# A change to a kernel

A Trainium2 kernel in Tile. Each change is traced through the code before it is run; then its result is given, and at the end why.

## The inputs

From the reference program:

~~~python
D_MODEL = 1024
BATCH = 1
SEQ = 128
DEPTH = 2
DEC_BATCH = 1
DEC_SEQ = 512
PAST_LEN = 128
GRID_W = 64
QK_DIM = 64
V_DIM = 2 * QK_DIM
N_HEADS = D_MODEL // (2 * QK_DIM)
FOURIER_GROUPS = 4
FOURIER_WIDTH = D_MODEL // 2
FOURIER_GROUP_DIM = FOURIER_WIDTH // FOURIER_GROUPS
QK_WIDTH = N_HEADS * 2 * QK_DIM
V_WIDTH = N_HEADS * V_DIM
GATE_WIDTH = 2 * D_MODEL
IN_WIDTH = FOURIER_WIDTH + 2 * QK_WIDTH + V_WIDTH + GATE_WIDTH
D_FF = ((8 * D_MODEL // 3 + 127) // 128) * 128
CONV_W = 3
Q_BLOCK = 128
ROPE_BASE = 10000.0
EPS = 1e-6
N_MOD = 6
kernel_name = 'diff_fnet_prefix_dit_step'
_drawn_inputs = setup_inputs
def setup_inputs(seed: int = 0) -> dict:
    key = jax.random.key(seed)
    ks = jax.random.split(key, 24)
    f32 = jnp.float32
    nrm = lambda k, s: jax.random.normal(k, s, dtype=f32)
    D = D_MODEL
    return {
        'x_prompt': nrm(ks[0], (BATCH, SEQ, D)),
        'x_sample': nrm(ks[1], (DEC_BATCH, DEC_SEQ, D)),
        'c': nrm(ks[2], (DEC_BATCH, D)),
        'cache_k': nrm(ks[3], (DEC_BATCH, DEPTH, PAST_LEN, N_HEADS, 2, QK_DIM)),
        'cache_v': nrm(ks[4], (DEC_BATCH, DEPTH, PAST_LEN, N_HEADS, V_DIM)),
        'c_ctx': nrm(ks[5], (D,)),
        'norm1_g': 1.0 + 0.02 * nrm(ks[6], (DEPTH, D)),
        'norm2_g': 1.0 + 0.02 * nrm(ks[7], (DEPTH, D)),
        'final_g': 1.0 + 0.02 * nrm(ks[8], (D,)),
        'w_ada': 0.5 * D ** -0.5 * nrm(ks[9], (DEPTH, D, N_MOD * D)),
        'b_ada': 0.01 * nrm(ks[10], (DEPTH, N_MOD * D)),
        'w_in': D ** -0.5 * nrm(ks[11], (DEPTH, D, IN_WIDTH)),
        'w_fourier': FOURIER_WIDTH ** -0.5 * nrm(ks[12], (DEPTH, FOURIER_WIDTH, D)),
        'lam_params': 0.1 * nrm(ks[13], (DEPTH, 4, QK_DIM)),
        'subln_g': 1.0 + 0.02 * nrm(ks[14], (DEPTH, V_DIM)),
        'w_attn': V_WIDTH ** -0.5 * nrm(ks[15], (DEPTH, V_WIDTH, D)),
        'w_o': D ** -0.5 * nrm(ks[16], (DEPTH, D, D)),
        'w_up': D ** -0.5 * nrm(ks[17], (DEPTH, D, 2 * D_FF)),
        'conv_w': CONV_W ** -0.5 * nrm(ks[18], (DEPTH, CONV_W, 2 * D_FF)),
        'conv_b': 0.01 * nrm(ks[19], (DEPTH, 2 * D_FF)),
        'w_down': D_FF ** -0.5 * nrm(ks[20], (DEPTH, D_FF, D)),
    }
def setup_inputs(seed=0):
    import zlib
    import numpy as np
    out = dict(_drawn_inputs(seed))
    spreads = {}
    factors = {'norm1_g': 2.895,
     'norm2_g': 6.352,
     'final_g': 8.683,
     'b_ada': 3.68,
     'lam_params': 8.0,
     'subln_g': 8.0,
     'conv_b': 8.0,
     'cache_k': 8.0,
     'cache_v': 8.0}
    for name, (base, spread) in spreads.items():
        noise = np.random.default_rng([zlib.crc32(name.encode()), seed]).standard_normal(out[name].shape)
        drawn = base * np.exp(spread * noise) if base else spread * noise
        out[name] = __import__('jax').numpy.asarray(drawn.astype(out[name].dtype))
    for name, factor in factors.items():
        out[name] = (out[name] * factor).astype(out[name].dtype)
    return out
~~~

## The kernel

This version passes the check below. Parts that the changes do not touch are left out, as marked.

~~~python
import math
from collections import deque
from contextlib import ExitStack
import numpy as np
import concourse.bass as bass
import concourse.tile as tile
from concourse import mybir
F32 = mybir.dt.float32
F32R = mybir.dt.float32r
AF = mybir.ActivationFunctionType
ALU = mybir.AluOpType
AX = mybir.AxisListType
PSUM = bass.MemoryType.PSUM
# ... lines 14 to 22 left out
SHUF = [(i + 16) % 32 for i in range(32)]
PSO = (192, 512)
NSLOT = 53
FF_ROUNDS = ((0, 8), (8, 8), (16, 6))
def make_tables():
# ... lines 28 to 37 left out
    cos = np.zeros((128, 512))
    sin = np.zeros((128, 512))
    for p in range(128):
# ... lines 41 to 44 left out
        cos[p] = np.cos(ang)
        sin[p] = np.sin(ang) * (-1.0 if i < 16 else 1.0)
    j = np.arange(128)
    w = 2 * np.pi * np.outer(j, j) / 128.0
    cj, sj = np.cos(w), np.sin(w)
    c128, s128 = np.cos(w) / 128.0, -np.sin(w) / 128.0
    s = np.arange(128)[:, None]
    u = np.arange(256)[None, :]
    ce = np.cos(2 * np.pi * s * u / 256.0) / 256.0
    co = np.cos(2 * np.pi * s * (2 * u + 1) / 512.0) / 256.0
    se = -np.sin(2 * np.pi * s * u / 256.0) / 256.0
    se[0] = 0.0
    so = -np.sin(2 * np.pi * s * (2 * u + 1) / 512.0) / 256.0
    so[0] = -np.where(np.arange(256) % 2 == 0, 1.0, -1.0) / 256.0
    small = np.concatenate([ident, sel], axis=1).astype(np.float32)
    big = np.concatenate([cos, sin, cj, sj, c128, s128, ce, co, se, so], axis=1).astype(np.float32)
    return small, big
class Kern:
    def __init__(self, tc, st, I, O):
        self.tc, self.nc, self.I, self.O = tc, tc.nc, I, O
# ... lines 65 to 72 stand in the diff
        self.big = mk("c_big", [128, 2560])
        self.ident = self.small[:, 0:128]
        self.sel = self.small[:, 128:130]
        b = self.big
        self.cos, self.sin = b[:, 0:512], b[:, 512:1024]
# ... lines 78 to 86 left out
        self.nlam = [mk(f"c_lam{l}", [128, 1]) for l in range(DEPTH)]
# ... lines 88 to 90 left out
        self.wl = [mk(f"w_l{i}", [128, 2048], F32R) for i in range(2)]
        self.sl = st.enter_context(tc.tile_pool(name="slots", bufs=1))
        self.free = deque(range(NSLOT))
# ... lines 94 to 99 stand in the diff
        self.loaded = 0
        self.cur = 0
        self.wseq = [i for i in range(self.n) if self.plan[i][2] == "w"]
        self.wpos = {i: j for j, i in enumerate(self.wseq)}
        self.split_q = deque()
        self.split_next = 0
        self.split_wait = False
# ... lines 107 to 112 stand in the diff
        self.low = min(self.low, len(self.free))
        t = self.sl.tile([128, TOK], dt, tag=f"slot{i}", name=f"slot{i}")
        self.slot_of[id(t)] = (i, t)
        return t
    def give(self, *slots):
        self.free.extend(self.slot_of.pop(id(t))[0] for t in slots)
    def split(self, src):
        nc = self.nc
        H, L = self.alloc(F32R), self.alloc(F32R)
        nc.scalar.copy(out=H, in_=src)
# ... lines 123 to 133 stand in the diff
        return self.sm.tile([128, n], F32, tag=name, name=name)
    def mid(self, name, n=128):
# ... lines 136 to 144 stand in the diff
        def cols(w, l, r0, kt, pieces):
            out, off = [], 0
            for c0, n in pieces:
                out.append((w[l, r0:r0 + kt * 128, c0:c0 + n].rearrange("(k p) n -> p k n", p=128), off, n))
                off += n
            return out, kt, off
# ... lines 151 to 158 left out
        def ada_next():
            if adaq:
                plan.append(adaq.popleft())
# ... lines 162 to 164 left out
        while adaq:
# ... lines 166 to 215 left out
    def pump_loads(self):
        while self.loaded < self.n and (self.loaded < 2 or self.done[self.loaded - 2]):
            i = self.loaded
            label, (pieces, kt, cols), kind = self.plan[i]
            dst = self.raw[i % 2][:, 0:kt * cols].rearrange("p (k n) -> p k n", n=cols)
            for src, off, n in pieces:
                self.nc.sync.dma_start(out=dst[:, :, off:off + n], in_=src)
# ... lines 223 to 226 left out
    def queue_split(self, j):
# ... lines 228 to 230 left out
        _, (_, kt, cols), _ = self.plan[i]
        n = kt * cols
        raw, h, lo = self.raw[i % 2], self.wh[j % 2], self.wl[j % 2]
        nc = self.nc
        for a in range(0, n, 512):
            b = min(n, a + 512)
            def fh(a=a, b=b):
                self.hcount += 1
                if self.hcount % 2:
                    nc.scalar.copy(out=h[:, a:b], in_=raw[:, a:b])
                else:
                    nc.gpsimd.tensor_scalar(out=h[:, a:b], in0=raw[:, a:b], scalar1=1.0, scalar2=0.0,
                                            op0=ALU.mult, op1=ALU.add)
            def fl(a=a, b=b, last=b == n):
                nc.vector.tensor_sub(out=lo[:, a:b], in0=raw[:, a:b], in1=h[:, a:b].bitcast(F32))
                if last:
                    self.finish_raw(i)
            self.split_q.append(fh)
            self.split_q.append(fl)
    def begin(self, *label):
# ... lines 251 to 253 left out
        _, (_, kt, cols), kind = self.plan[i]
        assert self.loaded > i
        if kind == "ada":
# ... lines 257 to 261 left out
        elif self.split_wait and self.pending == j:
            self.queue_split(j)
            self.split_wait = False
        while self.split_q:
            self.split_q.popleft()()
# ... lines 267 to 270 left out
        view = lambda t: t[:, 0:kt * cols].rearrange("p (k n) -> p k n", n=cols)
        return view(self.wh[j % 2]), view(self.wl[j % 2])
    def tick(self):
# ... lines 274 to 287 stand in the diff
            for c in chunks:
                o = ps[:, PSO[c]:PSO[c] + 320]
                t0 = 320 * c
                nc.tensor.matmul(out=o, lhsT=wh, rhs=xh[:, t0:t0 + 320], start=first, stop=False)
                nc.tensor.matmul(out=o, lhsT=wh, rhs=xl[:, t0:t0 + 320], start=False, stop=False)
            for c in chunks:
                o = ps[:, PSO[c]:PSO[c] + 320]
                t0 = 320 * c
                nc.tensor.matmul(out=o, lhsT=wl, rhs=xh[:, t0:t0 + 320], start=False, stop=last)
            self.tick()
            yield 0.41 * len(chunks)
    def vtile(self, o, W, X, t):
        nc = self.nc
        H, L = W
        for k in range(8):
            xh = X[k][0][:, 128 * t:128 * t + 128]
            xl = X[k][1][:, 128 * t:128 * t + 128]
# ... lines 305 to 307 left out
            if k % 2:
                self.tick()
                yield 0.66
    def ada_next(self):
        nc = self.nc
        if self.plan[self.cur][2] != "ada":
# ... lines 314 to 320 stand in the diff
        self.finish_raw(i)
        s = self.alloc()
        nc.scalar.copy(out=s[:, 0:512], in_=ps[:, 0:512])
        self.tick()
        yield 0.92
        for j in range(4):
            nc.tensor.matmul(out=ps[:, 512 + 2 * j:514 + 2 * j], lhsT=s[:, 128 * j:128 * j + 128], rhs=self.sel)
        self.give(s)
        mods = self.mods[l][:, 4 * cb:4 * cb + 4, :]
        bcol = self.vec[4][:, 48 * l + 4 * cb:48 * l + 4 * cb + 4]
# ... lines 331 to 338 stand in the diff
        i = 1 if n == 0 else 4
        g = self.vec[2 * l][:, 88 + 8 * n:96 + 8 * n]
        self.nc.vector.scalar_tensor_tensor(
            out=self.amul[l][n], in0=self.mods[l][:, 8 * i:8 * i + 8, :], scalar=1.0,
            in1=g.rearrange("p (m o) -> p m o", o=1).to_broadcast([128, 8, 2]), op0=ALU.add, op1=ALU.mult,
# ... lines 344 to 347 left out
    def square_acc(self, m, t0, t1):
        nc = self.nc
        if m == 0:
            nc.scalar.activation(out=self.acc[:, t0:t1], in_=self.x[m][:, t0:t1], func=AF.Square)
        else:
            s = self.alloc()
            nc.scalar.activation(out=s[:, t0:t1], in_=self.x[m][:, t0:t1], func=AF.Square)
            nc.vector.tensor_add(out=self.acc[:, t0:t1], in0=self.acc[:, t0:t1], in1=s[:, t0:t1])
            self.give(s)
    def rstd_cols(self, ps, c0, starts):
        nc = self.nc
        n = len(starts)
        for i, t in enumerate(starts):
            nc.tensor.matmul(out=ps[:, c0 + i:c0 + i + 1], lhsT=self.acc[:, t:t + 128], rhs=self.one)
        ms, rs = self.tiny("ms", 4), self.tiny("rs", 4)
        nc.vector.tensor_scalar(out=ms[:, 0:n], in0=ps[:, c0:c0 + n], scalar1=1.0 / D, scalar2=EPS, op0=ALU.mult, op1=ALU.add)
        nc.gpsimd.tensor_tensor(out=rs[:, 0:n], in0=ms[:, 0:n], in1=self.mh[:, 0:n], op=ALU.pow)
        return rs
    def rstd_rows(self, ps, c, rs):
        nc = self.nc
        for i, off in enumerate((0, 128, 192)):
            nc.tensor.matmul(out=ps[:, PSO[c] + off:PSO[c] + off + 128], lhsT=rs[:, i:i + 1].to_broadcast([128, 128]), rhs=self.ident)
    def hn_chunk(self, l, n, c, ps, hn):
# ... lines 371 to 373 left out
        R = ps[:, PSO[c]:PSO[c] + 320]
        def one(k):
            H, L = hn[k]
            tmp = self.alloc()
            nc.vector.tensor_mul(out=tmp[:, t0:t0 + 320], in0=self.x[k][:, t0:t0 + 320], in1=R)
            for a, b, s in segs:
                A, B = self.amul[l][n][:, k, s:s + 1], self.mod(l, 0 if n == 0 else 3, k, s)
                nc.scalar.activation(out=H[:, a:b], in_=tmp[:, a:b], func=AF.Identity, scale=A, bias=B)
                nc.gpsimd.tensor_scalar(out=tmp[:, a:b], in0=tmp[:, a:b], scalar1=A, scalar2=B, op0=ALU.mult, op1=ALU.add)
            nc.vector.tensor_sub(out=L[:, t0:t0 + 320], in0=tmp[:, t0:t0 + 320], in1=H[:, t0:t0 + 320].bitcast(F32))
            self.give(tmp)
        return [lambda k=k: one(k) for k in range(8)]
    def cache_load(self, l, h):
        ck = self.mid("ck")
        self.nc.sync.dma_start(out=ck, in_=self.I["cache_k"][0, l, :, h].rearrange("p m d -> p (m d)"))
        return ck
# ... lines 390 to 414 stand in the diff
            nc.gpsimd.tensor_scalar(out=KD[m][a:b], in0=kr[a:b], scalar1=1.0, scalar2=0.0, op0=ALU.mult, op1=ALU.add)
            nc.scalar.copy(out=KD[m][c:d], in_=kr[a:b])
        def lo(m):
            a, b = (0, 64) if m == 0 else (64, 128)
# ... lines 419 to 434 stand in the diff
                nc.scalar.activation(out=S[m][a:b, 0:512], in_=qr[a:b, 128:640], func=AF.Copy, scale=0.125)
        def lo(m):
            a, b = (0, 64) if m == 0 else (64, 128)
            c, d = (64, 128) if m == 0 else (0, 64)
            nc.vector.scalar_tensor_tensor(out=S[m][c:d, 0:512], in0=qr[a:b, 128:640], scalar=0.125,
# ... lines 440 to 458 stand in the diff
        v = [self.alloc(), self.alloc()]
        vp = self.mid("vp", 256)
# ... lines 461 to 463 left out
    def v_epi(self, l, p, ps, col, t, n):
        nc = self.nc
        v, vp = self.v[p]
        if t == 0:
            nc.scalar.copy(out=vp, in_=ps[:, col:col + 256])
            nc.sync.dma_start(out=self.O["state_v"][0, l, :, 2 * p:2 * p + 2].rearrange("t h d -> t (h d)"), in_=vp)
            col, t, n = col + 256, 1, n - 1
        if n:
            src = ps[:, col:col + 256 * n].rearrange("p (t h d) -> p t h d", h=2, d=128)
            for e in range(2):
                nc.scalar.copy(out=v[e][:, 128 * t:128 * (t + n)].rearrange("p (t d) -> p t d", d=128), in_=src[:, :, e, :])
# ... lines 475 to 488 stand in the diff
    def unit(self, l, h, qt):
        nc = self.nc
        hd = self.head[h]
        v, vp = self.v[h // 2]
        st = {}
        def soft(m, s_ap, n):
            nc.vector.tensor_reduce(out=st["nm"][:, m:m + 1], in_=s_ap, axis=AX.X, op=ALU.max, negate=True)
            p = st["p"][m]
# ... lines 497 to 541 stand in the diff
                nc.tensor.transpose(t[:, 896:1024], hd["pr"][:, 128:256], self.ident)
            for j in range(n):
                nc.tensor.transpose(t[:, 128 * j:128 * j + 128], pd[:, 128 * j:128 * j + 128], self.ident)
            if qt is None:
                sk = self.mid("sk")
                nc.scalar.copy(out=sk, in_=t[:, 896:1024])
                nc.sync.dma_start(out=self.O["state_k"][0, l, :, h].rearrange("t m d -> t (m d)"), in_=sk)
            self.give(pd)
            pt = st["pt"] = self.alloc()
            nc.scalar.copy(out=pt[:, 0:128 * n], in_=t[:, 0:128 * n])
        def V():
            t, pt = st["t"], st["pt"]
            n = 1 if qt is None else 5
            o = t[:, 640:768]
            for j in range(n):
                rhs = vp[:, 128 * (h % 2):128 * (h % 2) + 128] if qt is None else v[h % 2][:, 128 * j:128 * j + 128]
                nc.tensor.matmul(out=o, lhsT=pt[:, 128 * j:128 * j + 128], rhs=rhs, start=j == 0, stop=j == n - 1)
            self.give(pt)
            if qt == 3 and h % 2:
# ... lines 561 to 577 stand in the diff
        for g in range(4):
            f, ab, fo = self.f[g], self.alloc(), self.alloc()
            a, b = ab[:, 0:256], ab[:, 256:512]
            nc.vector.tensor_add(out=a, in0=f[:, 128:384], in1=f[:, 384:640])
            nc.vector.tensor_sub(out=b, in0=f[:, 128:384], in1=f[:, 384:640])
            yield
            for i, (src, op) in enumerate(((a, ALU.add), (b, ALU.subtract), (a, ALU.subtract), (b, ALU.add))):
                nc.vector.tensor_tensor(out=fo[:, 128 * i + 1:128 * i + 128], in0=src[:, 1:128], in1=src[:, 255:128:-1], op=op)
                z = 128 if i == 3 else 0
                nc.gpsimd.tensor_copy(out=fo[:, 128 * i:128 * i + 1], in_=src[:, z:z + 1])
                if i == 1:
                    yield
# ... lines 590 to 596 stand in the diff
            nc.tensor.matmul(out=s[:, 512:768], lhsT=f[:, 0:128], rhs=self.csj)
            nc.tensor.matmul(out=s[:, 768:769], lhsT=self.csj[:, 0:128], rhs=fa[:, g:g + 1])
            self.give(fo)
            X, xp, pm = self.alloc(), self.mid("xp", 256), self.tiny("pm", 2)
            nc.scalar.copy(out=X[:, 0:512], in_=s[:, 0:512])
            nc.vector.tensor_copy(out=xp, in_=s[:, 512:768])
            for i, sc in enumerate((1.0 / 256, -1.0 / 256)):
# ... lines 604 to 610 stand in the diff
                    nc.tensor.matmul(out=t[:, 256 * par:256 * par + 256], lhsT=X[:, 128 * i:128 * i + 128], rhs=self.ttab[i],
                                     start=e == 0, stop=e == 1)
            nc.tensor.matmul(out=t[:, 512:640], lhsT=xp[:, 0:128], rhs=self.c128, start=True, stop=False)
            nc.tensor.matmul(out=t[:, 512:640], lhsT=xp[:, 128:256], rhs=self.s128, start=False, stop=True)
            self.give(X)
# ... lines 616 to 618 left out
            nc.scalar.activation(out=fr[:, 130:640:4], in_=t[:, 1:256:2], func=AF.Identity, bias=pm[:, 1:2])
            nc.vector.tensor_copy(out=fr[:, 0:128], in_=t[:, 512:640])
            yield
# ... lines 622 to 636 stand in the diff
        yield from self.ada_next()
    def merge(self, l):
        nc = self.nc
# ... lines 640 to 645 left out
        for i in range(2):
            W = self.begin("wf", l, i)
            for e in range(4):
                m = 4 * i + e
                ps = self.psq()
                if todo:
                    self.later(lambda h=todo.popleft(): osplit(h))
                for _ in self.proj(ps, W, 128 * e, self.fr, 4):
                    pass
                self.later(lambda m=m, ps=ps: nc.vector.tensor_mul(out=self.gate[0][m], in0=self.gate[0][m], in1=ps[:, 192:832]))
        self.flush()
        for pr in self.fr:
            self.give(*pr)
# ... lines 659 to 666 left out
        for i in range(4):
            W = self.begin("wa", l, i)
            for e in range(2):
                m = 2 * i + e
                ps = self.psq()
                for _ in self.proj(ps, W, 128 * e, oX, 8):
                    pass
                self.later(*zops(m, ps))
        self.flush()
        for pr in oX:
            self.give(*pr)
        return Z
    def x_update(self, l, gi, m, ps, t0, t1):
        nc = self.nc
        x = self.x[m]
        for a, b, s in ((0, 128, 0), (128, 640, 1)):
            a, b = max(a, t0), min(b, t1)
            if a < b:
                nc.vector.scalar_tensor_tensor(out=x[:, a:b], in0=ps[:, 192 + a:192 + b], scalar=self.mod(l, gi, m, s),
                                               in1=x[:, a:b], op0=ALU.mult, op1=ALU.add)
    def run(self, gen):
        for _ in gen:
            pass
    def skewed(self, l, gi, label, X, kt, after_a, final=False):
        tiles = []
        self.hold = True
        for i in (2, 3):
            W = self.begin(*label, i)
            for e in range(2):
                ps = self.psq()
                tiles.append((2 * i + e, ps, W, 128 * e))
                self.run(self.proj(ps, W, 128 * e, X, kt, (0,)))
                def epi(m=2 * i + e, ps=ps):
                    self.x_update(l, gi, m, ps, 0, 320)
                    self.square_acc(m, 0, 320)
                    if final:
                        self.final_scale(m, 0, 320)
                self.later(epi)
        self.flush()
        hooks = after_a(tiles[3][1])
        for n, (m, ps, W, c0) in enumerate(tiles):
            self.run(self.proj(ps, W, c0, X, kt, (1,)))
            self.flush()
            self.x_update(l, gi, m, ps, 320, 640)
# ... lines 711 to 717 left out
    def norm_hooks(self, l, n, hn):
        def make(c):
            def hooks(ps):
                st = {}
                t0 = 320 * c
                def h0():
                    st["rs"] = self.rstd_cols(ps, 0 if c == 0 else 832, [t0, t0 + 128, t0 + 192])
                    if c:
                        self.give(self.acc)
                def h1():
                    self.rstd_rows(ps, c, st["rs"])
                    self.later(*self.hn_chunk(l, n, c, ps, hn))
# ... lines 730 to 732 left out
    def w_o(self, l, Z, hn):
        self.acc = self.alloc()
        for i in range(2):
            W = self.begin("wo", l, i)
            for e in range(2):
                m = 2 * i + e
                ps = self.psq()
                self.run(self.proj(ps, W, 128 * e, Z, 8))
                def epi(m=m, ps=ps):
                    self.x_update(l, 2, m, ps, 0, 640)
                    self.square_acc(m, 0, 640)
                self.later(epi)
        self.flush()
        mk = self.norm_hooks(l, 1, hn)
        self.skewed(l, 2, ("wo", l), Z, 8, mk(0))
        for pr in Z:
            self.give(*pr)
        return mk(1)
    def conv_ops(self, l, m, ps, y):
        nc = self.nc
        w0, w1, w2, cb = (f(m) for f in self.conv_cols(l))
        def tap(sh, w):
            def f():
                for a, b in ((128, 640), (0, 128)):
                    o0, o1, i0, i1 = (a + 1, b, a, b - 1) if sh < 0 else (a, b - 1, a + 1, b)
                    nc.vector.scalar_tensor_tensor(out=y[:, o0:o1], in0=ps[:, 192 + i0:192 + i1], scalar=w, in1=y[:, o0:o1],
                                                   op0=ALU.mult, op1=ALU.add)
            return f
        return [
            lambda: nc.scalar.activation(out=y, in_=ps[:, 192:832], func=AF.Identity, scale=w1, bias=cb),
            tap(-1, w0), tap(1, w2),
        ]
    def ff_ops(self, l, m, ps, yv):
        nc = self.nc
        yg = self.alloc()
# ... lines 768 to 772 left out
    def up(self, l, j, hn):
        yv = []
        for g in range(2):
            W = self.begin("up", l, g, j)
# ... lines 777 to 789 left out
    def up_first(self, l, hn, hooks_b):
        tiles, yv = [], []
        self.flush()
        st = {}
        self.hold = True
        tiles = [(g, e, self.psq()) for g in range(2) for e in range(2)]
        W = [None, None]
        for n, (g, e, ps) in enumerate(tiles):
# ... lines 798 to 805 left out
        for n, (g, e, ps) in enumerate(tiles):
# ... lines 807 to 810 left out
    def down(self, l, r):
        m0, n = FF_ROUNDS[r]
        self.flush()
        X = [self.ff[m0 + k] for k in range(n)]
        for i in range(4):
            W = self.begin("dn", l, r, i)
# ... lines 817 to 821 left out
        for pr in X:
            self.give(*pr)
    def down_last(self, l, after_a, final):
        m0, n = FF_ROUNDS[2]
        self.flush()
        X = [self.ff[m0 + k] for k in range(n)]
        self.acc = self.alloc()
        for i in range(2):
            W = self.begin("dn", l, 2, i)
            for e in range(2):
                m = 2 * i + e
                ps = self.psq()
                self.run(self.proj(ps, W, 128 * e, X, n))
                def epi(m=m, ps=ps):
                    self.x_update(l, 5, m, ps, 0, 640)
                    self.square_acc(m, 0, 640)
                    if final:
                        self.final_scale(m, 0, 640)
                self.later(epi)
        self.flush()
        self.skewed(l, 5, ("dn", l, 2), X, n, after_a, final)
        for pr in X:
            self.give(*pr)
    def final_scale(self, m, t0, t1):
        g = self.vec[4][:, 96 + m:97 + m]
        self.nc.gpsimd.tensor_scalar(out=self.x[m][:, t0:t1], in0=self.x[m][:, t0:t1], scalar1=g, scalar2=0.0, op0=ALU.mult, op1=ALU.add)
    def put_tokens(self, ps_of, rs, tiles):
        nc = self.nc
        for n, t in enumerate(tiles):
            ps = ps_of()
            dst = self.O["y_prompt"][0] if t == 0 else self.O["y_sample"][0, 128 * (t - 1):128 * t]
            for half in range(2):
# ... lines 854 to 856 left out
                s = self.alloc()
                if half:
                    nc.vector.tensor_scalar(out=s[:, 0:512], in0=ps[:, 512:1024], scalar1=rs[:, n:n + 1], scalar2=None, op0=ALU.mult)
                else:
                    nc.scalar.activation(out=s[:, 0:512], in_=ps[:, 0:512], func=AF.Copy, scale=rs[:, n:n + 1])
                nc.sync.dma_start(out=dst[:, 512 * half:512 * half + 512], in_=s[:, 0:512])
                self.give(s)
    def prologue(self):
        nc, I = self.nc, self.I
# ... lines 866 to 869 left out
        rows = [self.alloc() for _ in range(5)]
        for r in rows:
            nc.vector.memset(r[:, 0:128], 0.0)
        def ld(r, p0, src):
            nc.scalar.dma_start(out=rows[r][p0:p0 + src.shape[0], 0:128], in_=src)
# ... lines 875 to 880 left out
        self.x = [self.alloc() for _ in range(8)]
        xin = {}
        for t in range(5):
            src = I["x_prompt"][0] if t == 0 else I["x_sample"][0, 128 * (t - 1):128 * t]
            for half in range(2):
                s = xin[t, half] = self.alloc()
                nc.sync.dma_start(out=s[:, 0:512], in_=src[:, 512 * half:512 * half + 512])
# ... lines 888 to 898 left out
        for l in range(DEPTH):
            s = self.alloc()
            nc.scalar.dma_start(out=s[:, 0:256], in_=I["lam_params"][l].rearrange("a d -> (a d)").partition_broadcast(128))
            lams.append(s)
        ps = self.psq()
# ... lines 904 to 908 left out
        self.acc = self.alloc()
        for m in range(8):
            ps = self.psq()
# ... lines 912 to 916 left out
        ps = self.ps("s")
# ... lines 918 to 922 left out
        for l in range(DEPTH):
# ... lines 924 to 927 left out
            e = self.tiny("lam_e", 2)
            nc.vector.tensor_reduce(out=e, in_=s[:, 256:384].rearrange("p (a d) -> p a d", d=64), axis=AX.X, op=ALU.add)
            nc.scalar.activation(out=e, in_=e, func=AF.Exp)
            nc.vector.tensor_sub(out=self.nlam[l], in0=e[:, 1:2], in1=e[:, 0:1])
            nc.vector.tensor_scalar(out=self.nlam[l], in0=self.nlam[l], scalar1=-li, scalar2=None, op0=ALU.add)
            nc.vector.tensor_scalar(out=self.gsub[l], in0=self.vec[2 * l][:, 104:105], scalar1=1.0 - li, scalar2=None, op0=ALU.mult)
            self.give(s)
        for _ in range(8):
            self.run(self.ada_next())
        self.finish_a(0, 0)
    def layer_start(self, l, hn, hooks_b):
        nc = self.nc
        self.flush()
        self.psi = 0
        W = self.begin("kq", l, 0)
        pk, pq, pv, pt = self.psq(), self.psq(), self.psq(), self.psq()
        self.k_start(pk, l, 0)
        h = hooks_b(pt)
        self.run(self.proj(pk, W, 0, hn, 8, (0,)))
        h[0]()
        self.run(self.proj(pq, W, 128, hn, 8, (0,)))
        h[1]()
        self.hold = True
        V = self.begin("v", l, 0)
        self.v_alloc(l, 0)
        for t in range(2):
            self.run(self.vtile(pv[:, 256 * t:256 * t + 256], V, hn, t))
# ... lines 955 to 965 stand in the diff
        self.run(self.vtile(pt[:, 0:256], V, hn, 4))
        self.v_epi(l, 0, pt, 0, 4, 1)
    def layer(self, l, hn, hooks_b):
        self.head, self.v = {}, {}
# ... lines 970 to 975 stand in the diff
        def gen_for(h):
            if h % 2 and h < 7:
                yield from vgen[0]
            if h < 7:
                yield from self.kq_job(l, h + 1, hn)
                if h % 2 == 0 and h < 6:
                    vgen[0] = self.v_job(l, h // 2 + 1, hn)
                    for c in vgen[0]:
                        if c is None:
                            break
                        yield c
            else:
                self.f = [None] * 4
                for i in range(2):
                    yield from self.f_job(l, i, hn)
# ... lines 991 to 994 left out
        for h in range(8):
            self.flush()
# ... lines 997 to 1003 stand in the diff
                while spent < total * k / nsteps:
                    c = next(gen, None)
# ... lines 1006 to 1021 stand in the diff
                fill()
                pend.append((T, V, O))
            for _ in gen:
                pass
        self.flush()
        self.in_attn = False
        pend.pop(0)[2]()
        T, V, O = pend.pop()
        T()
        self.fr = [None] * 4
        self.gate = [[None] * 8, [None] * 8]
        def gates():
            for i in range(4):
                for g in range(2):
                    yield from self.gate_job(l, g, i, hn)
        G = gates()
        def some(c):
            while c > 0:
                x = next(G, None)
                if x is None:
# ... lines 1042 to 1044 left out
        V()
        some(2.4)
        O()
        for _ in self.fourier(l):
            some(1.6)
        some(1e9)
        self.flush()
        for pr in hn:
            self.give(*pr)
        self.finish_a(l, 1)
        Z = self.merge(l)
        hn2 = [(self.alloc(F32R), self.alloc(F32R)) for _ in range(8)]
# ... lines 1057 to 1067 left out
        for pr in hn2:
            self.give(*pr)
        if l + 1 < DEPTH:
            hn = [(self.alloc(F32R), self.alloc(F32R)) for _ in range(8)]
# ... lines 1072 to 1077 left out
    def all(self):
        self.in_attn = False
        self.fa = self.sm.tile([128, 4], F32, tag="fa", name="fa")
        self.prologue()
        hn = [(self.alloc(F32R), self.alloc(F32R)) for _ in range(8)]
        mk = self.norm_hooks(0, 0, hn)
        ps = self.ps("s")
        for f in mk(0)(ps):
            f()
        self.flush()
# ... lines 1088 to 1091 left out
        ps = self.psq()
        rs = self.rstd_cols(ps, 0, [0, 128])
        self.put_tokens(self.psq, rs, [0, 1])
        rs = self.rstd_cols(ps, 8, [256, 384, 512])
        self.put_tokens(self.psq, rs, [2, 3, 4])
def build(tc, I, O):
    with ExitStack() as st:
        k = Kern(tc, st, I, O)
# ... lines 1100 to 1102 left out
_INS = ["x_prompt", "x_sample", "c", "cache_k", "cache_v", "c_ctx", "norm1_g", "norm2_g", "final_g", "w_ada", "b_ada", "w_in",
        "w_fourier", "lam_params", "subln_g", "w_attn", "w_o", "w_up", "conv_w", "conv_b", "w_down"]
_OUTS = [("y_prompt", (1, 128, 1024)), ("y_sample", (1, 512, 1024)), ("state_k", (1, 2, 128, 8, 2, 64)), ("state_v", (1, 2, 128, 8, 128))]
def kernel(**inputs):
    import concourse.bacc as _bacc
    from concourse.bass_utils import run_bass_kernel_spmd as _run
    nc = _bacc.Bacc("TRN2", target_bir_lowering=False, num_devices=1)
    small, big = make_tables()
    src = {n: np.ascontiguousarray(inputs[n]) for n in _INS}
    src["t_small"], src["t_big"] = small, big
    arrays, I, O = {}, {}, {}
    for n, a in src.items():
        arrays[f"in_{n}"] = a
        I[n] = nc.dram_tensor(f"in_{n}", a.shape, mybir.dt.from_np(a.dtype), kind="ExternalInput").ap()
    for n, shape in _OUTS:
        O[n] = nc.dram_tensor(f"out_{n}", shape, F32, kind="ExternalOutput").ap()
    with tile.TileContext(nc) as tc:
        build(tc, I, O)
    r = _run(nc, [arrays], core_ids=[0])
    return tuple(r.results[0][f"out_{n}"] for n, _ in _OUTS)
~~~

## The check

Each version is built for the chip and then run in the instruction-level simulator with its race detector on. The run must end, and the outputs must be finite and agree with the reference within bounds. A version can fail by a data race, a semaphore race, a deadlock, NaN or inf, wrong values, a read of memory that it has not written, or a refusal by the build. The simulator fills memory that was never written with NaN and refuses most reads of bytes that still belong to an earlier tile. Tile gives a tile its slot at its first write; tiles of one tag take their slots in the order in which the code first writes them, while other ready work may be reordered; a deadlock over slots is found when the kernel is built.

## Change 1, to the kernel above

~~~diff
--- before.py
+++ after.py
@@ -65,8 +65,8 @@
         cp = st.enter_context(tc.tile_pool(name="const", bufs=1))
         self.sm = st.enter_context(tc.tile_pool(name="small", bufs=3))
         self.md = st.enter_context(tc.tile_pool(name="mid", bufs=2))
-        self.p_d = st.enter_context(tc.tile_pool(name="psd", bufs=2, space=PSUM))
-        self.p_s = st.enter_context(tc.tile_pool(name="pss", bufs=1, space=PSUM))
+        self.p_d = st.enter_context(tc.tile_pool(name="psd", bufs=1, space=PSUM))
+        self.p_s = st.enter_context(tc.tile_pool(name="pss", bufs=2, space=PSUM))
         self.p_t = st.enter_context(tc.tile_pool(name="pst", bufs=1, space=PSUM))
         mk = lambda name, shape, dt=F32: cp.tile(shape, dt, name=name)
         self.small = mk("c_small", [128, 130])
@@ -94,6 +94,9 @@
         self.slot_of = {}
         self.low = NSLOT
         self.q = deque()
+        self.pushed = self.popped = 0
+        self.psum_mark = self.s_mark = 0
+        self.turn = 0
         self.plan = self.make_plan()
         self.n = len(self.plan)
         self.done = [False] * self.n
@@ -107,6 +110,7 @@
         self.hold = False
         self.pending = 0
         self.hcount = 0
+        self.gi = 0
         self.psi = 0
     def alloc(self, dt=F32):
         i = self.free.popleft()
@@ -123,11 +127,17 @@
         nc.vector.tensor_sub(out=L, in0=src, in1=H.bitcast(F32))
         self.give(src)
         return H, L
-    def ps(self, kind):
+    def ps(self, kind, soft=False):
+        if not soft:
+            if kind == "s":
+                self.need(self.s_mark)
+                self.s_mark = self.pushed
+            else:
+                self.flush()
         pool = {"d": self.p_d, "s": self.p_s, "t": self.p_t}[kind]
         return pool.tile([128, 1024], F32, tag=kind, name="ps_" + kind)
     def psq(self):
-        k = "ddst"[self.psi % 4]
+        k = "dsst"[self.psi % 4]
         self.psi += 1
         return self.ps(k)
     def tiny(self, name, n=1):
@@ -136,9 +146,17 @@
         return self.md.tile([128, n], F32, tag=name, name=name)
     def later(self, *fs):
         self.q.extend(fs)
+        self.pushed += len(fs)
+        return self.pushed
+    def pop(self):
+        self.popped += 1
+        self.q.popleft()()
+    def need(self, mark):
+        while self.popped < mark:
+            self.pop()
     def flush(self):
         while self.q:
-            self.q.popleft()()
+            self.pop()
     def make_plan(self):
         I = self.I
         plan = []
@@ -274,14 +292,20 @@
         if self.split_wait and not self.hold and self.loaded > self.wseq[self.pending]:
             self.queue_split(self.pending)
             self.split_wait = False
-        if self.split_q:
-            self.split_q.popleft()()
-        if self.q:
-            self.q.popleft()()
-    def proj(self, ps, W, c0, X, kt, chunks=(0, 1), korder=None):
+        for _ in range(1 if self.in_attn else 2):
+            self.turn += 1
+            if self.split_q and (self.turn % 2 or not self.q):
+                self.split_q.popleft()()
+            elif self.q:
+                self.pop()
+    def proj(self, ps, W, c0, X, kt, chunks=(0, 1)):
+        if self.in_attn and len(chunks) == 2:
+            for c in chunks:
+                yield from self.proj(ps, W, c0, X, kt, (c,))
+            return
         nc = self.nc
         H, L = W
-        for n, k in enumerate(korder or range(kt)):
+        for n, k in enumerate(range(kt)):
             first, last = n == 0, n == kt - 1
             xh, xl = X[k][0], X[k][1]
             wh, wl = H[:, k, c0:c0 + 128], L[:, k, c0:c0 + 128]
@@ -314,7 +338,7 @@
             return
         _, l, cb, r = self.plan[self.cur][0]
         i, raw = self.begin("ada", l, cb, r)
-        ps = self.psa()
+        ps = self.dps()
         for j in range(4):
             nc.tensor.matmul(out=ps[32 * j:32 * j + 32, 0:512], lhsT=self.cs[:, 4 * r + j, :], rhs=raw[:, j, :],
                              tile_position=(0, 32 * j))
@@ -331,8 +355,11 @@
         base = mods if r else bcol.rearrange("p (j o) -> p j o", o=1).to_broadcast([128, 4, 2])
         nc.vector.tensor_tensor(out=mods, in0=ps[:, 512:520].rearrange("p (j c) -> p j c", c=2), in1=base, op=ALU.add)
         yield 0.3
-    def psa(self):
-        return self.ps("d") if self.in_attn else self.psq()
+    def dps(self):
+        if not self.in_attn:
+            return self.psq()
+        self.need(self.psum_mark)
+        return self.dt
     def mod(self, l, i, m, seg):
         return self.mods[l][:, 8 * i + m, seg:seg + 1]
     def finish_a(self, l, n):
@@ -390,25 +417,34 @@
     def k_start(self, ps, l, h):
         ck = self.cache_load(l, h)
         self.nc.tensor.transpose(ps[:, 64:192], ck, self.ident)
-    def rope(self, ps, dst, tmp):
-        nc = self.nc
-        src = ps[:, 320:832]
+    def rope_in(self, ps, c, dst, tmp):
+        nc = self.nc
+        a, b = (320, 512) if c == 0 else (512, 832)
+        d = slice(a - 192, b - 192)
         return [
-            lambda: nc.vector.stream_shuffle(tmp[:, 128:640], src, mask=SHUF),
-            lambda: (nc.vector.tensor_mul(out=dst[:, 128:640], in0=src, in1=self.cos),
-                     nc.gpsimd.tensor_tensor(out=tmp[:, 128:640], in0=tmp[:, 128:640], in1=self.sin, op=ALU.mult)),
+            lambda: nc.vector.stream_shuffle(tmp[:, d], ps[:, a:b], mask=SHUF),
+            lambda: nc.vector.tensor_mul(out=dst[:, d], in0=ps[:, a:b], in1=self.cos[:, a - 320:b - 320]),
+        ]
+    def rope_out(self, dst, tmp):
+        nc = self.nc
+        return [
+            lambda: nc.gpsimd.tensor_tensor(out=tmp[:, 128:640], in0=tmp[:, 128:640], in1=self.sin, op=ALU.mult),
             lambda: nc.vector.tensor_add(out=dst[:, 128:640], in0=dst[:, 128:640], in1=tmp[:, 128:640]),
         ]
-    def k_epi(self, ps, l, h):
-        nc = self.nc
-        hd = self.head[h] = dict(S=[self.alloc(F32R) for _ in range(2)], KD=[self.alloc(F32R) for _ in range(2)], KL=self.alloc(F32R),
-                                 pr=self.mid("qkp", 256))
-        kr, tmp = self.alloc(), self.alloc()
-        S, KD, KL = hd["S"], hd["KD"], hd["KL"]
-        ops = self.rope(ps, kr, tmp)
-        def pr():
-            nc.scalar.copy(out=kr[:, 0:128], in_=ps[:, 64:192])
-            nc.scalar.copy(out=hd["pr"][:, 128:256], in_=ps[:, 192:320])
+    def k_epi(self, ps, l, h, c):
+        nc = self.nc
+        if c == 0:
+            hd = self.head[h] = dict(S=[self.alloc(F32R) for _ in range(2)], KD=[self.alloc(F32R) for _ in range(2)],
+                                     KL=self.alloc(F32R), pr=self.mid("qkp", 256), t=[self.alloc(), self.alloc()])
+            kr, tmp = hd["t"]
+            def pr():
+                nc.scalar.copy(out=kr[:, 0:128], in_=ps[:, 64:192])
+                nc.scalar.copy(out=hd["pr"][:, 128:256], in_=ps[:, 192:320])
+            self.psum_mark = self.later(pr, *self.rope_in(ps, 0, kr, tmp))
+            return
+        hd = self.head[h]
+        kr, tmp = hd["t"]
+        KD, KL = hd["KD"], hd["KL"]
         def hi(m):
             a, b = (0, 64) if m == 0 else (64, 128)
             c, d = (64, 128) if m == 0 else (0, 64)
@@ -419,16 +455,19 @@
             nc.vector.tensor_sub(out=KL[a:b], in0=kr[a:b], in1=KD[m][a:b].bitcast(F32))
             if m:
                 self.give(kr, tmp)
-        ops.insert(2, pr)
-        ops += [lambda: hi(0), lambda: hi(1), lambda: lo(0), lambda: lo(1)]
-        return ops
-    def q_epi(self, ps, l, h):
-        nc = self.nc
-        S, qp = self.head[h]["S"], self.head[h]["pr"]
-        qr, tmp = self.alloc(), self.alloc()
-        ops = self.rope(ps, qr, tmp)
-        def pr():
-            nc.scalar.activation(out=qp[:, 0:128], in_=ps[:, 192:320], func=AF.Copy, scale=0.125)
+        self.psum_mark = self.later(*self.rope_in(ps, 1, kr, tmp))
+        self.later(*self.rope_out(kr, tmp), lambda: hi(0), lambda: hi(1), lambda: lo(0), lambda: lo(1))
+    def q_epi(self, ps, l, h, c):
+        nc = self.nc
+        hd = self.head[h]
+        S, qp = hd["S"], hd["pr"]
+        if c == 0:
+            hd["t"] = qr, tmp = self.alloc(), self.alloc()
+            self.psum_mark = self.later(
+                lambda: nc.scalar.activation(out=qp[:, 0:128], in_=ps[:, 192:320], func=AF.Copy, scale=0.125),
+                *self.rope_in(ps, 0, qr, tmp))
+            return
+        qr, tmp = hd["t"]
         def hi():
             for m in range(2):
                 a, b = (0, 64) if m == 0 else (64, 128)
@@ -440,19 +479,18 @@
                                            in1=S[m][a:b, 0:512].bitcast(F32), op0=ALU.mult, op1=ALU.subtract)
             if m:
                 self.give(qr, tmp)
-        ops.insert(2, pr)
-        ops += [hi, lambda: lo(0), lambda: lo(1)]
-        return ops
+        self.psum_mark = self.later(*self.rope_in(ps, 1, qr, tmp))
+        self.later(*self.rope_out(qr, tmp), hi, lambda: lo(0), lambda: lo(1))
     def kq_job(self, l, h, hn):
         W = self.begin("kq", l, h)
-        ps = self.ps("d")
+        ps = self.dps()
         self.k_start(ps, l, h)
-        yield from self.proj(ps, W, 0, hn, 8)
-        self.later(*self.k_epi(ps, l, h))
-        ps = self.ps("d")
-        yield from self.proj(ps, W, 128, hn, 8)
-        self.flush()
-        self.later(*self.q_epi(ps, l, h))
+        for c0, epi in ((0, self.k_epi), (128, self.q_epi)):
+            for c in range(2):
+                ma = self.psum_mark
+                yield from self.proj(ps, W, c0, hn, 8, (c,))
+                self.need(ma)
+                epi(ps, l, h, c)
         yield from self.ada_next()
     def v_alloc(self, l, p):
         nc = self.nc
@@ -475,14 +513,14 @@
     def v_job(self, l, p, hn):
         W = self.begin("v", l, p)
         self.v_alloc(l, p)
-        ps = self.ps("d")
+        ps = self.dps()
         for t in range(4):
             if t == 3:
                 yield None
             yield from self.vtile(ps[:, 256 * t:256 * t + 256], W, hn, t)
             if t % 2:
                 self.v_epi(l, p, ps, 256 * (t - 1), t - 1, 2)
-        ps = self.ps("d")
+        ps = self.dps()
         yield from self.vtile(ps[:, 0:256], W, hn, 4)
         self.v_epi(l, p, ps, 0, 4, 1)
         yield from self.ada_next()
@@ -497,45 +535,44 @@
             nc.scalar.activation(out=p[:, 0:n], in_=s_ap, func=AF.Exp, bias=st["nm"][:, m:m + 1], scale=1.0,
                                  accum_out=st["sum"][:, m:m + 1])
         def start():
-            st["nm"], st["sum"], st["r"] = self.tiny("nm", 2), self.tiny("sum", 2), self.tiny("r", 2)
+            st["nm"], st["sum"], st["r"], st["c"] = self.tiny("nm", 2), self.tiny("sum", 2), self.tiny("r", 2), self.tiny("c")
             st["p"] = [self.alloc(), self.alloc()]
         def combine(n):
             r, (p0, p1) = st["r"], st["p"]
             nc.vector.reciprocal(out=r, in_=st["sum"])
-            nc.vector.tensor_mul(out=r[:, 1:2], in0=r[:, 1:2], in1=self.nlam[l])
-            nc.gpsimd.tensor_scalar(out=p0[:, 0:n], in0=p0[:, 0:n], scalar1=r[:, 0:1], scalar2=0.0, op0=ALU.mult, op1=ALU.add)
-            nc.vector.scalar_tensor_tensor(out=p0[:, 0:n], in0=p1[:, 0:n], scalar=r[:, 1:2], in1=p0[:, 0:n], op0=ALU.mult, op1=ALU.add)
+            nc.vector.tensor_scalar(out=st["c"], in0=st["sum"][:, 0:1], scalar1=r[:, 1:2], scalar2=self.nlam[l],
+                                    op0=ALU.mult, op1=ALU.mult)
+            nc.vector.scalar_tensor_tensor(out=p0[:, 0:n], in0=p1[:, 0:n], scalar=st["c"], in1=p0[:, 0:n], op0=ALU.mult, op1=ALU.add)
             self.give(p1)
-        def s_map(m):
-            s = self.ps("s")
-            q = hd["S"][m][:, 128 * qt:128 * qt + 128]
-            kd, kl = hd["KD"][m], hd["KL"]
-            a, b = (0, 64) if m == 0 else (64, 128)
-            for c in range(2):
-                o = s[:, PSO[c]:PSO[c] + 320]
-                ks = slice(320 * c, 320 * c + 320)
-                nc.tensor.matmul(out=o, lhsT=q, rhs=kd[:, ks], start=True, stop=False)
-                nc.tensor.matmul(out=o, lhsT=q[a:b], rhs=kl[a:b, ks], start=False, stop=True)
-            soft(m, s[:, 192:832], 640)
-        def S0():
+        def S():
             start()
             if qt is None:
-                s = self.ps("s")
+                s = self.ps("s", True)
                 for m in range(2):
                     a, b = (0, 64) if m == 0 else (64, 128)
                     nc.tensor.matmul(out=s[:, 512 * m:512 * m + 128], lhsT=hd["pr"][a:b, 0:128], rhs=hd["pr"][a:b, 128:256])
                 for m in range(2):
                     soft(m, s[:, 512 * m:512 * m + 128], 128)
-            else:
-                s_map(0)
-        def S1():
-            if qt is not None:
-                s_map(1)
-            combine(128 if qt is None else 640)
+                combine(128)
+                return
+            s = [self.ps("s", True), self.ps("s", True)]
+            q = [hd["S"][m][:, 128 * qt:128 * qt + 128] for m in range(2)]
+            for m in range(2):
+                for c in range(2):
+                    nc.tensor.matmul(out=s[m][:, PSO[c]:PSO[c] + 320], lhsT=q[m], rhs=hd["KD"][m][:, 320 * c:320 * c + 320],
+                                     start=True, stop=False)
+            for c in range(2):
+                for m in range(2):
+                    a, b = (0, 64) if m == 0 else (64, 128)
+                    nc.tensor.matmul(out=s[m][:, PSO[c]:PSO[c] + 320], lhsT=q[m][a:b], rhs=hd["KL"][a:b, 320 * c:320 * c + 320],
+                                     start=False, stop=True)
+            for m in range(2):
+                soft(m, s[m][:, 192:832], 640)
+            combine(640)
             if qt == 3:
                 self.give(*hd["S"], *hd["KD"], hd["KL"])
         def T():
-            t = st["t"] = self.ps("t")
+            t = st["t"] = self.ps("t", True)
             pd = st["p"][0]
             n = 1 if qt is None else 5
             if qt is None:
@@ -561,17 +598,17 @@
                 self.give(*v)
             ss, ms, rs = self.tiny("oss"), self.tiny("oms"), self.tiny("ors")
             junk, on = self.mid("junk"), self.mid("on")
-            nc.scalar.activation(out=junk, in_=o, func=AF.Square, accum_out=ss)
+            nc.scalar.activation(out=junk, in_=o, func=AF.Square, scale=st["r"][:, 0:1], accum_out=ss)
             nc.gpsimd.tensor_scalar(out=ms, in0=ss, scalar1=1.0 / 128, scalar2=EPS, op0=ALU.mult, op1=ALU.add)
             nc.gpsimd.tensor_tensor(out=rs, in0=ms, in1=self.mh[:, 0:1], op=ALU.pow)
-            nc.vector.tensor_scalar(out=on, in0=o, scalar1=rs, scalar2=None, op0=ALU.mult)
+            nc.vector.tensor_scalar(out=on, in0=o, scalar1=st["r"][:, 0:1], scalar2=rs, op0=ALU.mult, op1=ALU.mult)
             st["on"] = on
         def O():
             t = st["t"]
             nc.tensor.transpose(t[:, 768:896], st["on"], self.ident)
             c = 0 if qt is None else 128 + 128 * qt
             nc.scalar.activation(out=self.o[h][:, c:c + 128], in_=t[:, 768:896], func=AF.Copy, scale=self.gsub[l])
-        return S0, T, S1, V, O
+        return S, T, V, O
     def fourier(self, l):
         nc = self.nc
         fa = self.fa
@@ -590,7 +627,7 @@
             nc.gpsimd.tensor_copy(out=fa[:, g:g + 1], in_=a[:, 128:129])
             self.give(ab)
             yield
-            s = self.ps("s")
+            s = self.ps("t", True)
             for i in range(4):
                 c0 = 128 * (i // 2)
                 nc.tensor.matmul(out=s[:, 128 * i:128 * i + 128], lhsT=fo[:, 128 * i:128 * i + 128], rhs=self.csj[:, c0:c0 + 128])
@@ -604,7 +641,7 @@
                 nc.vector.tensor_scalar(out=pm[:, i:i + 1], in0=s[:, 768:769], scalar1=sc, scalar2=None, op0=ALU.mult)
             yield
             yield
-            t = self.ps("t")
+            t = self.ps("t", True)
             for par in range(2):
                 for e in range(2):
                     i = 2 * e + par
@@ -622,15 +659,22 @@
     def f_job(self, l, i, hn):
         W = self.begin("f", l, i)
         for e in range(2):
-            ps = self.ps("d")
-            yield from self.proj(ps, W, 128 * e, hn, 8)
+            ps = self.dps()
             f = self.f[2 * i + e] = self.alloc()
-            self.later(lambda f=f, ps=ps: self.nc.vector.tensor_copy(out=f, in_=ps[:, 192:832]))
+            for c in range(2):
+                ma = self.psum_mark
+                yield from self.proj(ps, W, 128 * e, hn, 8, (c,))
+                self.need(ma)
+                self.psum_mark = self.later(lambda f=f, ps=ps, c=c: self.nc.vector.tensor_copy(
+                    out=f[:, 320 * c:320 * c + 320], in_=ps[:, PSO[c]:PSO[c] + 320]))
         yield from self.ada_next()
+    def gps(self):
+        self.gi += 1
+        return self.ps("ds"[self.gi % 2])
     def gate_job(self, l, g, i, hn):
         W = self.begin("g", l, g, i)
         for e in range(2):
-            ps = self.ps("d")
+            ps = self.gps()
             yield from self.proj(ps, W, 128 * e, hn, 8)
             s = self.gate[g][2 * i + e] = self.alloc()
             self.later(lambda s=s, ps=ps: self.nc.scalar.activation(out=s, in_=ps[:, 192:832], func=AF.Sigmoid))
@@ -955,11 +999,12 @@
         self.v_epi(l, 0, pv, 0, 0, 2)
         self.flush()
         self.run(self.proj(pk, W, 0, hn, 8, (1,)))
-        self.later(*self.k_epi(pk, l, 0))
+        self.k_epi(pk, l, 0, 0)
+        self.k_epi(pk, l, 0, 1)
         self.run(self.proj(pq, W, 128, hn, 8, (1,)))
         self.hold = False
-        self.flush()
-        self.later(*self.q_epi(pq, l, 0))
+        self.q_epi(pq, l, 0, 0)
+        self.q_epi(pq, l, 0, 1)
         for t in (2, 3):
             self.run(self.vtile(pv[:, 256 * t:256 * t + 256], V, hn, t))
         self.v_epi(l, 0, pv, 512, 2, 2)
@@ -970,6 +1015,8 @@
         self.o = [None] * 8
         self.layer_start(l, hn, hooks_b)
         self.in_attn = True
+        self.dt = self.ps("d")
+        self.psum_mark = 0
         prev = deque()
         vj = None
         vgen = [None]
@@ -997,7 +1044,7 @@
             self.o[h] = self.alloc()
             gen, total, spent = gen_for(h), cost(h), 0.0
             seq = [self.unit(l, h, qt) for qt in (None, 0, 1, 2, 3)]
-            nsteps, k = 5 * 4, 0
+            nsteps, k = 5 * 3, 0
             def fill():
                 nonlocal spent, k
                 k += 1
@@ -1006,16 +1053,13 @@
                     if c is None:
                         break
                     spent += c
-            for u in seq:
-                S0, T, S1, V, O = u
-                S0()
+            for S, T, V, O in seq:
+                S()
                 if len(pend) > 1:
                     pend.pop(0)[2]()
                 fill()
                 if pend:
                     pend[-1][0]()
-                fill()
-                S1()
                 fill()
                 if pend:
                     pend[-1][1]()
~~~

### Trace

1. Hunks in order.
 - Pools: `psd` bufs 2→1, `pss` 1→2, `pst` stays 1.
 - Init: counters `pushed`, `popped`, marks `psum_mark`, `s_mark`, and `turn`, `gi`.
 - `ps` gains `soft`; a hard request drains the queue (`need(s_mark)` or `flush`). `psq` cycles "dsst".
 - `later`/`pop`/`need` count closures; `tick` alternates the two queues; `proj` splits into chunks in attention and loses `korder`.
 - `psa` becomes `dps`, which returns one standing tile `self.dt`.
 - `rope` splits into `rope_in`/`rope_out`; `k_epi`, `q_epi`, `kq_job`, `f_job` work per chunk on `dt`, and `v_job` takes `dt` too.
 - `unit`: both maps sit in two `s` tiles, normalisation is deferred through `c` and `r`, and S0/S1 merge.
 - `fourier` takes `t` instead of `s`; `gate_job` alternates d/s; `layer_start` and the `layer` loop follow.

2. PSUM space. A [128, 1024] F32 tile is 4096 B, two banks. 1·2 + 2·2 + 1·2 = 8 banks, exactly the 8 of 2 KiB that the Trainium skill's PSUM page gives. It fits.

3. Does a matmul into `dt` get issued in code before the readers of its old contents? First trip of `kq_job`: `dps` runs `need(self.psum_mark)`, so older readers are emitted. `k_start` writes 64:192, and K chunk 0 writes 192:512 (bank 0). `k_epi(...,0)` queues `pr` and `rope_in` on 320:512. K chunk 1 writes 512:832 (bank 1), then `need(ma)` emits the bank 0 readers. Q chunk 0 may now rewrite 192:512. After it, `need(ma)` emits K's chunk 1 readers, before Q chunk 1 writes 512:832. Each overwrite follows its readers in code, and Tile supplies the waits.

4. Do the start flags harm the transpose of `ck`? `start=True` on K chunk 0 clears bank 0's bits, not its data, and nothing accumulates onto 64:192. Each chunk's group lies alone in its bank at that moment.

5. Rope ranges. c=0: PSUM 320:512, tmp and dst 128:320, cos 0:192. c=1: PSUM 512:832, dst 320:640, cos 192:512. Together they cover 512 columns. `rope_out` then reads tmp 128:640, with both halves written earlier in the same queue; `pr` fills kr 0:128 before `hi`.

6. `hd["t"]` is overwritten by `q_epi` while K closures wait. Those closures hold the local names `kr, tmp = hd["t"]`, bound before the overwrite, so they keep K's tiles.

7. Slots. Q's pair may now be allocated before K's `lo(1)` gives its own. Head 5: x 8, hn 16, o 6, current S/KD/KL 5, next 5, K pair 2, Q pair 2, v 4, probabilities 3 = 51 of 53. Head 6 late: 8+16+7+5+5+2+2+2+3 = 50. Head 6 early, before the old v pair is given, with K's chunk 0 allocated: 8+16+7+5+7+4+3 = 50. `self.free.popleft()` does not run empty. The gates phase keeps its allocation points and costs: x 8, hn 16, o 8 and gates 16 are 48; the change does not touch `fourier`'s own allocation lines.

8. Other users of `dt`. `v_job` pauses at t == 3 with 512:768 not yet evacuated. For even h the generator ends there, and odd h begins with `yield from vgen[0]`, so no K, Q or ada write comes between. ada writes 0:512 and 512:520 after `need(psum_mark)` and reads inline. `f_job` copies `PSO[c]:PSO[c]+320` (192:512, 512:832) into 0:320 and 320:640; its second tile calls `dps` first.

9. Entry to attention. `layer_start` takes pk=d, pq=s, pv=s, pt=t. `self.dt = self.ps("d")` flushes, so pk's and pq's readers are emitted before any new d or s write. Resetting `psum_mark = 0` is harmless after that flush.

10. Soft `s` tiles. Each sample unit takes two; all readers (`soft`) are emitted inside S. Nothing but the units takes s in attention, because ada, K, Q, v and f use `dt`. Bank groups: KD for (m,c) starts, KL for (m,c) stops, in four separate banks. The alternating row halves `q[m][a:b]` in the KL pass write different tiles for m = 0 and m = 1, so different row tiles do not meet in one bank.

11. Algebra. c = sum0·(1/sum1)·nlam and p0 ← p0 + c·p1, so r0·p0 is the former difference. `Square` with scale r0 gives the same sum of squares, and `on` multiplies by r0 and rs. Scalars are [128,1] F32 in both slots, and only `in0=o` comes from PSUM. Legal, and equal up to rounding.

12. Does `r` survive? It is read at V(u-1), after S(u). Live tiles are u-1 and u, with bufs=3. The `on` tile and `t` tile keep the order O(u-2), T(u-1), V(u-1); `pend` entries (T, V, O) match indices 0, 1, 2. Three fills per unit match `nsteps = 15`.

13. `s_mark`. In ordinary `psq` runs, tile n-2's readers are pushed before request n-1, so the mark covers them. `up_first` requests four tiles before any reader. If the phase then puts an s next, the mark could be stale. The replaced tile's readers are still separate closures needing only finished matmuls, and the new first write merely waits for the slot. That order closes no cycle. The phase depends on how many ada jobs run among the gates, whose plan is left out.

14. `fourier` on one `t` slot: s is fully read before the yield, and the printed reads of t precede its yield. An ada tile of kind t may straddle a yield, but its continuation needs nothing from fourier. Gate tiles: d flushes; for s, the reader is pushed at least two gates earlier.

15. Queue bookkeeping. `pushed` grows only in `later`, and `popped` only in `pop`; `need` stops at marks never beyond `pushed`. Left-out callers of `psa` or `korder` cannot be checked.

16. Weighing: no fault was found. The riskiest access is Q chunk 0 rewriting bank 0 of the standing `dt`, closed by `self.need(ma)` after K chunk 1. Residual risk lies in t/s slot order around the ada jobs and in tight slot counts. The forecast is a pass.

Verdict before the run: it passes the check (chance of passing: 82 in 100).

### Result

The version passed the check.

## Why change 1 passed

A near version deadlocked:

~~~text
DeadlockException: Deadlock detected!
Tile ps_d_4567 (needed by I-4568, InstMatmult from kernel.py::337) is waiting for a slot of tag 'd' of pool 'psd' (bufs=1); all of that tag's slots are held by ps_d_4486.
If the tiles on a line above must be live at the same time, raise bufs= for their tag or give some of them another tag.
  line 1157, in kernel: with tile.TileContext(nc) as tc:
~~~

From that version to this one:

~~~diff
--- before.py
+++ after.py
@@ -96,5 +96,5 @@
         self.q = deque()
         self.pushed = self.popped = 0
-        self.psum_mark = 0
+        self.psum_mark = self.s_mark = 0
         self.turn = 0
         self.plan = self.make_plan()
@@ -128,5 +128,11 @@
         self.give(src)
         return H, L
-    def ps(self, kind):
+    def ps(self, kind, soft=False):
+        if not soft:
+            if kind == "s":
+                self.need(self.s_mark)
+                self.s_mark = self.pushed
+            else:
+                self.flush()
         pool = {"d": self.p_d, "s": self.p_s, "t": self.p_t}[kind]
         return pool.tile([128, 1024], F32, tag=kind, name="ps_" + kind)
@@ -542,5 +548,5 @@
             start()
             if qt is None:
-                s = self.ps("s")
+                s = self.ps("s", True)
                 for m in range(2):
                     a, b = (0, 64) if m == 0 else (64, 128)
@@ -550,5 +556,5 @@
                 combine(128)
                 return
-            s = [self.ps("s"), self.ps("s")]
+            s = [self.ps("s", True), self.ps("s", True)]
             q = [hd["S"][m][:, 128 * qt:128 * qt + 128] for m in range(2)]
             for m in range(2):
@@ -567,5 +573,5 @@
                 self.give(*hd["S"], *hd["KD"], hd["KL"])
         def T():
-            t = st["t"] = self.ps("t")
+            t = st["t"] = self.ps("t", True)
             pd = st["p"][0]
             n = 1 if qt is None else 5
@@ -622,5 +628,5 @@
             self.give(ab)
             yield
-            s = self.ps("s")
+            s = self.ps("t", True)
             for i in range(4):
                 c0 = 128 * (i // 2)
@@ -636,5 +642,5 @@
             yield
             yield
-            t = self.ps("t")
+            t = self.ps("t", True)
             for par in range(2):
                 for e in range(2):
~~~

The easiest place to break is the single `d` slot outside attention, now that `psd` has `bufs=1`. `gate_job` takes a tile from `gps`, runs `proj`, and only queues its reader: `self.later(lambda s=s, ps=ps: self.nc.scalar.activation(...))`. The next `d` request may come from another gate, or from `ada_next` through `dps` and `psq`. Without a drain, the matmul that `ada_next` writes into the new tile comes before that queued read.

The near version's `ps` was only the `pool.tile` call. Its message shows this shape: ps_d_4567, first needed by matmul I-4568, waits while ps_d_4486 holds the only slot of tag 'd'. Counting from the hunk headers, `kernel.py::337` there is the matmul in `ada_next`. The holder is likely a gate tile; the message names neither its phase nor its remaining reader.

Here a hard request for `d` or `t` runs `self.flush()`, so every queued reader is emitted first. A hard `s` request runs `self.need(self.s_mark)`, enough for the two-slot tag while the older tile's readers are already in the mark.

Inside attention one standing `self.dt` serves all jobs, and `self.need(ma)` emits one bank's readers before that bank is rewritten. The soft requests in `unit` skip the drain; its readers are emitted inline. The rule, that a slot's readers must be written before its next tenant where they would otherwise queue behind work that needs that tenant, comes from the message and these lines.

On a chip. No chip run of this version is shown, and a pass in the simulator leaves that open.

The trace in hindsight. The forecast was right. Steps 3, 8 and 9 carry it: `need` before each rewrite of `dt`, and the flush on entry. The flush that the near version lacked is named in steps 1 and 9, but for the gates it gets only "`d` flushes" in step 14, and step 16 ranks the `dt` rewrite as riskiest instead.

Step 13 gives too little reason: "the new first write merely waits for the slot. That order closes no cycle." The near run deadlocked on a first write waiting for a held slot. Step 14 reasons the same way about an ada tile of kind t that straddles a yield: its continuation begins with a matmul, which would be written behind `fourier`'s matmul waiting for that one `t` slot, so needing nothing from `fourier` does not make it safe. The pass clears only the order of this build. The stale `s_mark` doubt after `up_first` is settled for this build only, by the pass.

Step 7's gates sum of 48 omits `self.f`: four slots, making 52 of 53. Their lifetimes rest on left-out lines; the pass settles that they fit. Step 13's phase also rests on the left-out plan.

To carry over. When a change cuts a PSUM tag to one slot while its readers sit in a deferred queue, check at every request for that tag, side jobs such as `ada_next` included, that the old tile's readers are emitted before the new tile's first write.
